# A change to a kernel

A Trainium2 kernel in raw Bass. Each change is traced through the code before it is run; then its result is given, and at the end why.

## The inputs

From the reference program:

~~~python
D_MODEL = 1024
BATCH = 1
SEQ = 256
DEPTH = 1
GRID_W = 64
N_META = 16
EPS = 1e-6
NA_HEADS = 8
NA_HEAD_DIM = 64
NA_WIDTH = NA_HEADS * NA_HEAD_DIM
NA_WIN_H = 8
NA_WIN_W = 16
HG_HEADS = 4
HG_DK = 128
HG_DV = 128
HG_KDIM = HG_HEADS * HG_DK
HG_VDIM = HG_HEADS * HG_DV
HG_CHUNK = 16
D_FF = 4 * D_MODEL
IN_SPLIT = (NA_WIDTH, NA_WIDTH, NA_WIDTH,
            HG_KDIM, HG_KDIM, HG_KDIM, HG_VDIM, HG_VDIM,
            D_MODEL, D_MODEL)
IN_COLS = sum(IN_SPLIT)
DEPTH_2 = 2
CHUNK = 64
POOL_WINDOWS = (2, 4, 8, 16)
POOL_GROUP = D_MODEL // 4
POOL_WIDTH = 4 * POOL_GROUP
SGU_LEN = 128
SGU_HEAD_DIM = 128
SGU_WIDTH = D_MODEL
SGU_HEADS = SGU_WIDTH // SGU_HEAD_DIM
GLA_HEADS = 4
GLA_KW = D_MODEL // 2
GLA_VW = D_MODEL
GLA_DK = GLA_KW // GLA_HEADS
GLA_DV = GLA_VW // GLA_HEADS
GLA_RANK = 16
GLA_TAU = 16.0
SB_HEAD_DIM = 128
SB_WIDTH = D_MODEL
SB_HEADS = SB_WIDTH // SB_HEAD_DIM
SB_QBLOCK = 128
EVEN_IN = sum(EVEN_SIZES)
ODD_IN = sum(ODD_SIZES)
N_ODD = DEPTH_2 // 2
def setup_inputs(seed=0):
    out = dict(first_inputs(seed))
    for name, value in second_inputs(seed + 1).items():
        if name != "x":
            out[name + "_2"] = value
    return out
def setup_inputs(seed=0):
    import zlib
    import numpy as np
    out = dict(_drawn_inputs(seed))
    spreads = {}
    factors = {'hg_norm': 3.026,
     'na_rpb': 6.484,
     'hg_lb_logits': 3.232,
     'pool_scale_2': 4.539,
     'sgu_norm_g_2': 8.0,
     'sgu_b_2': 3.517,
     'gla_gate_b_2': 7.006,
     'gla_norm_g_2': 8.0}
    for name, (base, spread) in spreads.items():
        noise = np.random.default_rng([zlib.crc32(name.encode()), seed]).standard_normal(out[name].shape)
        drawn = base * np.exp(spread * noise) if base else spread * noise
        out[name] = __import__('jax').numpy.asarray(drawn.astype(out[name].dtype))
    for name, factor in factors.items():
        out[name] = (out[name] * factor).astype(out[name].dtype)
    return out
~~~

## The kernel

This version passes the check below. Parts that the changes do not touch are left out, as marked.

~~~python
from contextlib import ExitStack
import numpy as np
import concourse.bass as bass
from concourse import mybir
F32 = mybir.dt.float32
F32R = mybir.dt.float32r
U8 = mybir.dt.uint8
ALU = mybir.AluOpType
ACT = mybir.ActivationFunctionType
AX = mybir.AxisListType
EPS = 1e-6
NRAW = 6
# ... lines 13 to 26 left out
    CCOLS[_n] = (sum(w for _, w in CCOLS.values()), _w)
NCST = sum(w for _, w in CCOLS.values())
def plan():
# ... lines 30 to 44 stand in the diff
    mat("w_o", 0, 1024)
    mat("w_up", 0, 1024)
    for g in range(4):
        if g > 0:
            mat("w_up", 1024 * g + 256, 1024 * g + 1024)
        if g < 3:
            mat("w_up", 1024 * g + 1024, 1024 * g + 1280)
# ... lines 52 to 58 stand in the diff
    mat("even_in", 1536, 2048)
    out.append(("m", "pool_w", 4, 4, 0, 256))
    mat("even_in", 4096, 5120)
    mat("even_out", 0, 1024)
# ... lines 63 to 69 stand in the diff
        mat("odd_in", 3088 + 256 * p, 3344 + 256 * p)
        mat("odd_in", 4112 + 256 * p, 4368 + 256 * p)
    mat("odd_out", 0, 1024)
    mat("odd_out", 0, 1024, k0=8)
# ... lines 74 to 83 left out
def flat(x):
    return x.rearrange("p a b -> p (a b)")
SHARED = {"gla_act": ("la", "decay", "glr", "go_ln", "go_rs", "go_sq"),
          "gla_dve": ("gla_at", "gla_inv", "gla_keys", "gla_q", "go_copy", "go_gated", "log_a", "lr_neg", "rest", "scan"),
          "gla_pool": ("at_zero", "far_s", "gla_far", "go_normed"),
          "recurrence_act": ("ro_ln", "ro_rs", "ro_sq", "at_meta", "at_off"),
          "recurrence_pool": ("fq", "hm", "hm_s"),
# ... lines 91 to 97 stand in the diff
class Counts:
    def __init__(self, sem):
        self.sem, self.sems, self.n, self.last, self.value, self.by = sem, {}, {}, {}, {}, {}
# ... lines 101 to 108 left out
    def up(self, name, *events):
        key = SHARE.get(name, name)
        assert self.by.setdefault(key, self.owner) == self.owner, name
        self.n[key] = self.last[name] = self.n.get(key, 0) + 1
        for ev in events:
            assert not self.known or self.value[name, ev] == self.n[key], (name, ev)
            self.value[name, ev] = self.n[key]
        return self.of(name), 1
    def at(self, name, event):
        return self.of(name), self.value[name, event] if self.known else self.value.get((name, event), 1)
    def now(self, name):
        return self.of(name), self.last[name]
    def second(self):
        self.n, self.last, self.known = {}, {}, True
# ... lines 123 to 128 left out
class Engine:
    def __init__(self, real):
        self.real, self.reached = real, {}
    def wait_ge(self, sem, value):
        if self.reached.get(sem.name, 0) < value:
            self.reached[sem.name] = value
            self.real.wait_ge(sem, value)
# ... lines 136 to 141 left out
    def activation(self, *a, **k):
        return self.real.activation(*a, **k)
    def copy(self, *a, **k):
        return self.real.copy(*a, **k)
# ... lines 146 to 161 left out
    def tensor_scalar(self, *a, **k):
        return self.real.tensor_scalar(*a, **k)
    def tensor_tensor(self, *a, **k):
        return self.real.tensor_tensor(*a, **k)
    def tensor_tensor_scan(self, *a, **k):
        return self.real.tensor_tensor_scan(*a, **k)
class Walk:
    def __init__(self, unit_of, feed, between):
        self.unit_of, self.feed, self.between = unit_of, feed, between
        self.side, self.steps, self.left = [], 1, set()
# ... lines 172 to 181 left out
    def drain(self):
        while self.side:
            self.once()
    def tiles(self, label, name, c0, c1, start, unit, leave, k0=0, nk=8, width=256, t0=0):
        nb, kn = width // 128, 8 if width == 128 else 4
        for n, col in enumerate(range(c0, c1, width)):
            tiles = [t0 + nb * n + b for b in range(nb)]
            start(tiles)
            for q in range(0, nk, kn):
                j = self.unit_of[name, k0 + q, col]
                self.feed(j)
                unit(j, q, kn, tiles)
                self.between()
                if q + kn < nk:
                    self.step()
            self.step()
# ... lines 198 to 211 stand in the diff
            self.left.add((label, col - c0))
class Feed:
# ... lines 214 to 232 left out
def nothing(*a):
    pass
def build(nc, ws, par, cst, msk, xt, biasd, late, bsd, wtd, crd, out):
# ... lines 236 to 239 left out
    with ExitStack() as ctx:
# ... lines 241 to 245 left out
        up, at, now = c.up, c.at, c.now
# ... lines 247 to 275 left out
        fb = sbt(ph1, "fb", [128, 4, 256])
        kb = sbt(ph1, "kb", [128, 4, 256])
# ... lines 278 to 288 left out
        sP = [sbt(pna, f"sP{i}", [128, 272]) for i in range(4)]
        PT = [sbt(pna, f"PT{i}", [128, 2, 256]) for i in range(2)]
        PTm = [sbt(pna, f"PTm{i}", [16, 256]) for i in range(2)]
        nmr = [sbt(pna, f"nm{i}", [128, 3]) for i in range(4)]
# ... lines 293 to 311 left out
        B0h, B0l, B1h, B1l = (in_rows(x, 256) for x in (*B0s, *B1s))
        F0h, F0l, F1h, F1l = (in_rows(x, 264) for x in (*B0s, *B1s))
        B0, B1, F0, F1 = (B0h, B0l), (B1h, B1l), (F0h, F0l), (F1h, F1l)
        XA = (XAh[:, :, 16:272], XAl[:, :, 16:272])
# ... lines 316 to 329 left out
        gb = sbt(ph3, "gb", [128, 8, 256])
        vn = sbt(ph3, "vn", [128, 2, 1024])
        ss = sbt(ph3, "ss", [128, 2, 8])
# ... lines 333 to 342 left out
        gv = sbt(pgl, "gv", [128, 2, 1024])
# ... lines 344 to 363 left out
        def bk(*key):
            return banks[bank_of[key]] if c.known or key in bank_of else banks[0]
        ALONE = ("k", "zf", "a", "qk", "glr")
        def tile(label, t, n=256):
# ... lines 368 to 382 left out
        def wide(x, g):
            return x[:, 2 * g:2 * g + 2, :]
# ... lines 385 to 399 left out
        def half(j):
            n = j % NSPLIT
            o = 32 if n % 2 != streams(j) else 0
            return wh[:, n, o:o + 1024], wl[:, n, o:o + 1024]
# ... lines 404 to 457 left out
        def tensor_program(e):
# ... lines 459 to 464 left out
            class Banks:
                def __init__(self, base):
                    self.base, self.freed, self.i = base, [()] * 4, 0
                def take(self, *key):
                    while self.freed[self.i % 4] is None:
                        self.i += 1
                    n = self.i % 4
                    self.i += 1
                    for event in self.freed[n]:
                        e.wait_ge(*at(*event))
                    self.freed[n] = None
                    bank_of[key] = self.base + n
                    return banks[self.base + n]
                def give(self, key, *events):
                    self.freed[bank_of[key] - self.base] = events
            main, side = Banks(0), Banks(4)
            def three(dst, a, b, first, last, low_first):
                for n, (i, j) in enumerate([(1, 0), (0, 0), (0, 1)] if low_first else [(0, 1), (0, 0), (1, 0)]):
                    m = e.matmul(dst, a[i], b[j], start=first and n == 0, stop=last and n == 2)
                return m
            def t_tiles(label, name, c0, c1, X, ready, freed, k0=0, nk=8, n0=0, n1=256, width=256, xk=0, t0=0,
                        ring_of=lambda t: main):
                if label not in ALONE:
                    t_pairs(label, name, c0, c1, X, ready, freed, main, k0, t0, None, nk, n0, xk)
                    return
                def start(tiles):
                    for t in tiles:
                        ring_of(t).take(label, t)
                def unit(j, q, kn, tiles):
                    e.wait_ge(*low_at(j))
                    hi, lo = (x.rearrange("p (k n) -> p k n", n=width) for x in half(j))
                    for k in range(kn):
                        for event in ready(xk + q + k):
                            e.wait_ge(*at(*event))
                        for b, t in enumerate(tiles):
                            s = slice(128 * b, 128 * b + 128)
                            last = q + k == nk - 1
                            m = three(bk(label, t)[:, 0:n1 - n0], (hi[:, k, s], lo[:, k, s]),
                                      (X[0][:, xk + q + k, n0:n1], X[1][:, xk + q + k, n0:n1]),
                                      q + k == 0, last, True)
                            ends = [(label, t)] * last + [("unit", j)] * (k == kn - 1 and b == len(tiles) - 1)
                            if ends:
                                m.then_inc(*up("mm", *ends))
                def leave(tiles):
                    for t in tiles:
                        ring_of(t).give((label, t), *freed(t))
                w.tiles(label, name, c0, c1, start, unit, leave, k0, nk, width, t0)
# ... lines 512 to 514 left out
            def t_pairs(label, name, c0, c1, X, ready, freed, ring, k0=0, t0=0, group=None, nk=8, n0=0, xk=0):
                base = label if group is None else label[:-1]
                opens, ends = group in (None, 0), group in (None, 3)
# ... lines 518 to 520 left out
                def unit(j, q, kn, tiles):
                    e.wait_ge(*low_at(j))
                    hi, lo = (x.rearrange("p (k n) -> p k n", n=256) for x in half(j))
                    for k in range(4):
                        for event in ready(xk + q + k):
                            e.wait_ge(*at(*event))
                        for b, t in enumerate(tiles):
                            s = slice(128 * b, 128 * b + 128)
                            m = three(tile(label, t), (hi[:, k, s], lo[:, k, s]),
                                      (X[0][:, xk + q + k, n0:n0 + 256], X[1][:, xk + q + k, n0:n0 + 256]),
                                      opens and q + k == 0 and b == 0, ends and q + k == nk - 1 and b == 1, True)
                    m.then_inc(*up("mm", *[("unit", j)] + [(label, t) for t in tiles] * (q + 4 == nk)))
                def leave(tiles):
                    if ends:
                        ring.give((base, tiles[0] // 2), *[event for t in tiles for event in freed(t)])
                w.tiles(label, name, c0, c1, start, unit, leave, k0, nk, t0=t0)
            def t_rows(label, name, c0, c1, X, ready, freed, tokens):
# ... lines 538 to 555 stand in the diff
                    for b in range(len(tokens)):
                        main.give((label, col, b), *freed(b, col))
                w.rows(label, name, c0, c1, start, unit, leave)
# ... lines 559 to 567 left out
            def square_sums(site, last, *freed):
                todo = [(5,), (6, 7)]
                def go():
                    if todo and last in w.left:
                        for k in todo.pop(0):
                            square_sum(site, k, *freed)
                sums.append(go)
# ... lines 575 to 579 left out
            def X_of(site):
                return lambda k: (("xa_high", (site, k)), ("xa_low", (site, k)))
            X, XM = XA, (XAh, XAl)
# ... lines 583 to 595 left out
            def attention():
                for s in range(10):
                    if s < 8:
                        po = 64 * (s % 2)
# ... lines 600 to 607 left out
                    if 1 <= s <= 8:
                        for t in range(2):
                            ps = side.take("turn", s - 1, t)
                            S = sP[(2 * (s - 1) + t) % 4]
                            e.wait_ge(*at("prob", (s - 1, t)))
# ... lines 613 to 616 left out
                            e.transpose(ps[0:16, 256:384], S[:, 0:16], cst_("ident")).then_inc(
                                *up("turn", (s - 1, t)))
                            side.give(("turn", s - 1, t), ("turned", (s - 1, t)))
                            yield
# ... lines 621 to 644 stand in the diff
                yield
                def levels(g):
                    for b in LEVELS:
# ... lines 648 to 661 left out
                        else:
                            for hh in range(2):
                                y = q_[:, 2 * g + hh, :] if b == 0 else Yl[g][:, hh, :]
                                for t in range(2):
                                    c0 = 256 * hh + 128 * t
# ... lines 667 to 669 left out
                            side.give(("level", g, b), ("at_off", g) if b == 128 else ("at_diag", (g, b)))
                        m.then_inc(*up("level", (g, b)))
                yield from in_turn(levels(0), levels(1))
                for hh in range(4):
# ... lines 674 to 680 stand in the diff
                    e.matmul(ps[:, 0:256], iM[:, 128 * hh:128 * hh + 128], ATm[:, hh, :], start=False,
                             stop=True).then_inc(*up("ro", hh))
                    side.give(("ro", hh), ("ro_copy", hh))
# ... lines 684 to 697 left out
            t_rows("i", "w_in", 3072, 3584, XM, X_of("mix"), lambda b, col: [("i", (col, b))], (0, 16, 144))
            def g20_free(t):
                return [("silu", ("g", t)) if t < 4 else ("tanh", ("gate", t))]
            t_tiles("g20", "w_in", 3584, 5632, X, X_of("mix"), g20_free)
# ... lines 702 to 708 stand in the diff
            square_sums("mlp", ("o", 7), ("rs", "mlp"))
            t_pairs("o", "w_o", 0, 1024, XA, lambda k: [("x2_high", k), ("x2_low", k)], lambda t: [("h_o", t)], main)
            def up_tiles(g, c0, c1, t0=0):
                t_pairs(f"up{g}", "w_up", 1024 * g + c0, 1024 * g + c1, B1, unnormed("mlp"),
# ... lines 713 to 727 left out
            def pool_side():
                for g in range(4):
                    for _ in range(2 + g // 2):
# ... lines 731 to 737 stand in the diff
                hi, lo = (x.rearrange("p (k n) -> p k n", n=256) for x in half(j))
                for t in range(4 * n, 4 * n + 4):
# ... lines 740 to 749 left out
                    if t % 2:
                        m.then_inc(*up("mm", ("pw", t - 1), ("pw", t), *[("unit", j)] * (t % 4 == 3)))
# ... lines 752 to 771 left out
            t_tiles("gb", "even_in", 4096, 5120, X, X_of("even"), lambda t: [("silu", ("gb", t))])
# ... lines 773 to 791 left out
            def gla():
                for _ in range(5):
                    yield
                for hh in range(4):
# ... lines 796 to 798 left out
                    for n in range(4):
                        po, co = 64 * (n % 2), 64 * (n // 2)
# ... lines 801 to 807 left out
                    side.give(("gs", hh), ("gla_at", hh))
                    yield
# ... lines 810 to 816 stand in the diff
                                 stop=False)
                        m = e.matmul(ps[:, 256 * v + 128:256 * v + 256], gv[:, 1, vs], At[hh % 2][:, 256:384],
# ... lines 819 to 838 left out
            t_tiles("glr", "odd_in", 2048, 2176, F0, unnormed("odd"), lambda t: [("glr_norm", 0)], n1=258,
                    width=128, ring_of=lambda t: side)
# ... lines 841 to 874 left out
                t_tiles(f"sq{p}", "odd_in", 2064 + 256 * p, 2320 + 256 * p, X, X_of("odd"),
                        lambda t: [("sb_q", 2 * p + t)])
                t_tiles(f"sk{p}", "odd_in", 3088 + 256 * p, 3344 + 256 * p, X, X_of("odd"),
                        lambda t: [("sb_k", 2 * p + t)])
# ... lines 879 to 889 left out
        def scalar_program(e):
# ... lines 891 to 908 left out
                def take(self):
                    while self.freed[self.i % len(self.freed)] is None:
                        self.i += 1
                    n = self.i % len(self.freed)
                    self.i += 1
                    for event in self.freed[n]:
                        e.wait_ge(*at(*event))
                    self.freed[n] = None
                    return n
                def give(self, n, *events):
                    self.freed[n] = events
            squares, thr = Ring(4), Ring(2)
            def tiles(label, name, c0, c1, leave, **k):
                w.tiles(label, name, c0, c1, nothing, nothing, leave, **k)
# ... lines 923 to 1007 left out
            def attention():
                for s in range(10):
                    if s < 8:
                        for t in range(2):
                            S, nm = sP[(2 * s + t) % 4], nmr[(2 * s + t) % 4]
                            e.wait_ge(*at("most", (s, t)))
                            e.activation(S[:, :], S[:, :], ACT.Exp, bias=nm[:, 0:1],
                                         accum_out=nm[:, 1:2]).then_inc(*up("exp", (s, t)))
                            yield
                    if 1 <= s <= 8:
                        hh = s - 1
                        for t in range(2):
                            ps = bk("turn", hh, t)
                            e.wait_ge(*at("turn", (hh, t)))
                            if hh >= 2:
                                e.wait_ge(*at("pv", hh - 2))
                            e.copy(PT[hh % 2][:, :, 128 * t:128 * t + 128],
                                   ps[:, 0:256].rearrange("p (a c) -> p a c", a=2))
                            e.copy(PTm[hh % 2][:, 128 * t:128 * t + 128],
# ... lines 1027 to 1061 stand in the diff
            def recurrence():
                yield
                def levels(g):
                    e.wait_ge(*at("gates", ("zb", 2 * g + 1)))
                    e.copy(SF[g][:, :, :], wide(ff, g))
                    e.copy(EP[g][:, :, :], wide(fb, g)).then_inc(*up("factors", g))
                    F_, B_, KF, KB = (wide(z, g) for z in (ff, fb, kf, kb))
                    last = None
                    for b in LEVELS:
# ... lines 1071 to 1084 left out
                        last = b
# ... lines 1086 to 1119 left out
            def g20(ts):
                for t in ts:
# ... lines 1122 to 1124 left out
                    dst = gna[:, t - 4, :] if t < 12 else ghg[:, t - 12, :]
# ... lines 1126 to 1213 left out
            def pool_side():
                for g in range(4):
                    for _ in range(2 + g // 2):
                        yield
                    for n in range(2):
                        e.wait_ge(*at("pf", g))
                        e.wait_ge(*at("mm", b_end["p"]))
                        e.copy(B1h[:, 2 * g + n, 0:256], pf[g % 2][:, n, :]).then_inc(*up("p_high", 2 * g + n))
            w.side.append(pool_side())
            def straight(label, dst):
# ... lines 1224 to 1238 stand in the diff
                for hh in range(8):
                    yield
            w.side.append(sgu())
            def ga_out(ts):
                if ts[0] == 0:
                    e.wait_ge(*at("vn_mean", 1))
                    e.activation(ss[:, :, 4:5], ss[:, :, 4:5], ACT.Ln, bias=EPS, scale=1.0 / 1024).then_inc(
                        *up("vn_rs", "ln"))
                    e.wait_ge(*now("vn_rs"))
                    e.activation(ss[:, :, 5:6], ss[:, :, 4:5], ACT.Exp, scale=-0.5).then_inc(*up("vn_rs", "rs"))
# ... lines 1249 to 1272 left out
            tiles("gb", "even_in", 4096, 5120, gb_out)
# ... lines 1274 to 1317 left out
            def gla():
# ... lines 1319 to 1352 left out
                for r in range(2):
# ... lines 1354 to 1356 left out
                    e.wait_ge(*now("go_ln"))
# ... lines 1358 to 1360 left out
                for j in range(8):
# ... lines 1362 to 1365 left out
                    e.copy(B0h[:, j, 0:256], oG[j // 2][:, 256 * (j % 2):256 * (j % 2) + 256]).then_inc(
                        *up("ya1_high", j))
                    yield
# ... lines 1369 to 1375 stand in the diff
            w.drain()
            w.steps = 1
            table(LN_SET)
            def breaking(hh):
# ... lines 1380 to 1383 left out
                e.copy(z[:, :], bk("sz", hh)[:, 0:384]).then_inc(*up("sb_z", hh))
                e.wait_ge(*now("sb_z"))
# ... lines 1386 to 1388 left out
                e.wait_ge(*now("sb_s"))
# ... lines 1390 to 1418 left out
                tiles(f"sq{p}", "odd_in", 2064 + 256 * p, 2320 + 256 * p, sb_to(f"sq{p}", qq, "sb_q", 128 ** -0.5))
                tiles(f"sk{p}", "odd_in", 3088 + 256 * p, 3344 + 256 * p, sb_to(f"sk{p}", kk, "sb_k", 1.0))
# ... lines 1421 to 1427 left out
        def vector_program(e):
            c.start("dve")
            feed = Feed(items)
            def feed_for(j):
                for i, u, it in feed.until(j + 1 + AHEAD):
                    if it[0] == "m":
                        e.wait_ge(*at("high", u))
                        hi, lo = half(u)
                        e.tensor_tensor(lo, slot(i), hi.bitcast(F32), ALU.subtract).then_inc(*up("low", u))
# ... lines 1437 to 1440 left out
                    e.scalar_tensor_tensor(slot(i), slot(i), 0.5, crow[:, :], ALU.mult, ALU.mult,
                                           accum_out=adaT[:, layer, t:t + 1]).then_inc(*up("ada", i))
# ... lines 1443 to 1463 left out
            def low(dst, v, high, name, event):
                e.wait_ge(*at(*high))
                e.tensor_tensor(dst[1], v, dst[0].bitcast(F32), ALU.subtract).then_inc(*up(name, event))
# ... lines 1467 to 1529 left out
            def tiles(label, name, c0, c1, leave, **k):
                w.tiles(label, name, c0, c1, nothing, nothing, leave, **k)
            def rows(label, name, c0, c1):
                w.rows(label, name, c0, c1, nothing, nothing, nothing)
# ... lines 1534 to 1566 left out
            e.wait_ge(*now("lb"))
            e.reciprocal(LB[3], LB[0]).then_inc(*up("lb", "recip"))
            e.wait_ge(*now("lb"))
            for i in (1, 2):
                e.tensor_tensor(LB[i], LB[i], LB[3], ALU.mult).then_inc(*up("lb", ("share", i)))
            e.wait_ge(*now("lb"))
            e.tensor_scalar(LB[4], LB[2], 0.25, None, ALU.mult).then_inc(*up("lb", "kc"))
            e.scalar_tensor_tensor(LB[0], LB[2], 0.5, LB[1], ALU.mult, ALU.add).then_inc(*up("lb", "fa"))
            e.tensor_scalar(LB[3], LB[2], 0.5, None, ALU.mult).then_inc(*up("lb", "fb"))
            e.wait_ge(*at("lb", "kc"))
            e.tensor_scalar(LB[5], LB[4], -1.0, None, ALU.mult).then_inc(*up("lb", "nkc"))
            def attention():
                def mask(hh):
                    e.wait_ge(one["bias"], 16)
# ... lines 1581 to 1596 stand in the diff
                        mask(s + 1)
# ... lines 1598 to 1603 stand in the diff
                            if s >= 2:
                                e.wait_ge(*at("turn", (s - 2, t)))
                            e.tensor_tensor(S[:, 16:272], ps[:, 16:272], bias[:, s, 128 - 128 * t:384 - 128 * t],
                                            ALU.add).then_inc(*up("score_grid", (s, t)))
                            e.tensor_copy(S[:, 0:16], ps[:, 0:16]).then_inc(*up("score", (s, t)))
                            e.wait_ge(*now("score_grid"))
# ... lines 1610 to 1631 stand in the diff
                    o = 16 if d == 0 else 0
                    for t in ts:
                        tt = th_of((label, t))
                        e.wait_ge(*at("tanh", (label, t)))
                        e.wait_ge(*at("lb", "nkc"))
                        todo = [(f_[:, t, :], tt[:, o:o + 256], "fb", "fa"), (k_[:, t, :], tt[:, o:o + 256], "nkc", "kc")]
                        if d == 0:
                            todo += [(fm[:, 0, t, :], tt[:, 0:16], "fb", "fa"), (fm[:, 1, t, :], tt[:, 0:16], "nkc", "kc")]
                        for dst, x, by, plus in todo:
# ... lines 1641 to 1649 stand in the diff
            e.tensor_copy(K8[:, :, :].rearrange("p l c -> p (l c)"), m32).then_inc(*up("masks", 0))
            e.wait_ge(*at("par", "c"))
            e.scalar_tensor_tensor(crow[:, :], flat(gna[:, 0:4, :]), 1.0, crow[:, :], ALU.add, ALU.mult).then_inc(
                *up("vs", "c"))
            def recurrence():
                yield
                def levels(g):
# ... lines 1657 to 1659 left out
                    for b in LEVELS:
                        if b == 0:
                            e.tensor_tensor(Xl[g][:, :, :], KF, KB, ALU.add).then_inc(*up("xl", g))
# ... lines 1663 to 1753 left out
            def up_low(g):
                def leave(ts):
                    for t in ts:
                        hi, lo = u_parts(g)
# ... lines 1758 to 1797 left out
            def pool_side():
                for g in range(4):
# ... lines 1800 to 1808 left out
                    e.wait_ge(*now("pf_s"))
# ... lines 1810 to 1812 left out
                    e.wait_ge(*now("pf_s"))
# ... lines 1814 to 1818 left out
            w.side.append(pool_side())
            rows("vn", "even_in", 2048, 3072)
# ... lines 1821 to 1830 stand in the diff
                    name + "_low", j)
            def sgu():
                for hh in range(8):
                    e.wait_ge(*at("sgu", hh))
                    e.wait_ge(one["bS"], 16)
                    e.scalar_tensor_tensor(
                        uT[:, hh, 16:272].rearrange("p (a c) -> p a c", a=2),
                        bk("sgu", hh)[:, 0:256].rearrange("p (a c) -> p a c", a=2), par_("sgu_g", hh),
                        bc(bS[:, hh, :], [[0, 2], [1, 128]]), ALU.mult, ALU.add).then_inc(*up("sgu_z", hh))
# ... lines 1840 to 1883 left out
            tiles("gb", "even_in", 4096, 5120, gb_out)
# ... lines 1885 to 2027 left out
                e.tensor_tensor(z[:, :], bk("after", hh)[:, 0:384], z[:, :], ALU.add).then_inc(*up("sb_sum", hh))
# ... lines 2029 to 2043 left out
                tiles(f"sq{p}", "odd_in", 2064 + 256 * p, 2320 + 256 * p, nothing)
                tiles(f"sk{p}", "odd_in", 3088 + 256 * p, 3344 + 256 * p, nothing)
# ... lines 2046 to 2060 left out
        def gpsimd_program(e):
            c.start("pool")
            w = Walk(unit_of, nothing, nothing)
            def tiles(label, name, c0, c1, leave=nothing, **k):
                w.tiles(label, name, c0, c1, nothing, nothing, leave, **k)
            def rows(label, name, c0, c1):
                w.rows(label, name, c0, c1, nothing, nothing, nothing)
            def squares(*sites):
                def leave(ts):
                    for site in sites:
                        for t in ts:
                            if 1 <= t < 6:
                                a, b = sq_of(site, 0), sq_of(site, t)
                                e.wait_ge(*at("sq", (site, t)))
                                if t > 1:
                                    e.wait_ge(*at("sq_add", (site, t - 1)))
                                e.tensor_tensor(a[:, 0:256], a[:, 0:256], b[:, 0:256], ALU.add).then_inc(
                                    *up("sq_add", (site, t)))
# ... lines 2079 to 2089 stand in the diff
                for s in range(14, -1, -1):
                    e.wait_ge(*now("hm_s"))
                    e.tensor_tensor(Hm[:, :, s:s + 1], Hm[:, :, s + 1:s + 2], fm[:, 0, :, s + 1:s + 2],
                                    ALU.mult).then_inc(*up("hm_s", s))
                e.wait_ge(*now("hm_s"))
                e.tensor_tensor(Hm[:, :, :], Hm[:, :, :], fm[:, 1, :, :], ALU.mult).then_inc(*up("hm", 0))
                yield
                def levels(g):
# ... lines 2098 to 2101 left out
                    e.tensor_tensor(F_, F_, wide(q_, g), ALU.mult).then_inc(*up("fq", (g, 0)))
                    e.tensor_tensor(B_, B_, wide(q_, g), ALU.mult).then_inc(*up("fq", (g, 1)))
                    last = None
                    for b in LEVELS:
# ... lines 2106 to 2116 left out
                        last = b
# ... lines 2118 to 2153 left out
            def pool_side():
                for g in range(4):
# ... lines 2156 to 2158 left out
                    e.wait_ge(*now("pad"))
                    for n in range(g + 1):
                        o = (s1, s2)[n % 2]
                        if n:
                            e.wait_ge(*now("window"))
                        elif g:
                            e.wait_ge(*at("pf_s", (g - 1, 1)))
                        e.tensor_tensor(o[:, :, 16:272], cur[:, :, 16:272], cur[:, :, 16 - sh:272 - sh],
                                        ALU.add).then_inc(*up("window", (g, n)))
                        cur, sh = o, 2 * sh
# ... lines 2169 to 2175 stand in the diff
            tiles("u", "even_in", 1536, 2048, t0=4)
            w.drain()
            tiles("gb", "even_in", 4096, 5120)
            tiles("eo0", "even_out", 0, 1024)
            tiles("eo1", "even_out", 0, 1024, squares("odd"), k0=8)
            def gla():
                def far(g):
# ... lines 2183 to 2187 left out
                    e.wait_ge(*at("decay", ("ends", g)))
# ... lines 2189 to 2222 left out
                tiles(f"sq{p}", "odd_in", 2064 + 256 * p, 2320 + 256 * p)
                tiles(f"sk{p}", "odd_in", 3088 + 256 * p, 3344 + 256 * p)
# ... lines 2225 to 2265 left out
    col, w = i[:, None] % 64, np.arange(64)[None, :]
# ... lines 2267 to 2323 left out
~~~

## The check

Each version is built for the chip and then run in the instruction-level simulator with its race detector on. The run must end, and the outputs must be finite and agree with the reference within bounds. A version can fail by a data race, a semaphore race, a deadlock, NaN or inf, wrong values, a read of memory that it has not written, or a refusal by the build. The simulator fills memory that was never written with NaN and refuses most reads of bytes that still belong to an earlier tile.

## Change 1, to the kernel above

~~~diff
--- before.py
+++ after.py
@@ -30,15 +30,15 @@
     out = []
     def mat(name, c0, c1, k0=0, nk=8, w=256):
         for c in range(c0, c1, w):
-            for k in range(k0, k0 + nk, 4):
-                out.append(("m", name, k, 4, c, w))
+            for k in range(k0, k0 + nk, 1024 // w):
+                out.append(("m", name, k, 1024 // w, c, w))
     mat("w_in", 512, 1024)
     mat("w_in", 0, 512)
-    mat("w_in", 1024, 1536)
+    mat("w_in", 1024, 1536, w=512)
     mat("w_in", 2048, 2560)
     mat("w_in", 2560, 3072)
     mat("w_in", 1536, 2048)
-    mat("w_in", 3072, 3584)
+    mat("w_in", 3072, 3584, w=512)
     mat("w_in", 3584, 6144)
     mat("w_na_out", 0, 1024, nk=4)
     mat("w_hg_out", 0, 1024, nk=4)
@@ -52,7 +52,7 @@
         mat("w_down", 0, 1024, k0=8 * g)
     first = len(out)
     mat("even_in", 0, 1024)
-    mat("even_in", 2048, 3072)
+    mat("even_in", 2048, 3072, w=512)
     mat("even_in", 3072, 4096)
     mat("even_in", 1024, 1536)
     out.append(("m", "pool_w", 0, 4, 0, 256))
@@ -63,7 +63,7 @@
     mat("even_out", 0, 1024, k0=8)
     out.append(("m", "odd_in", 0, 8, 2048, 128))
     mat("odd_in", 0, 1024)
-    mat("odd_in", 1024, 2048)
+    mat("odd_in", 1024, 2048, w=512)
     mat("odd_in", 5136, 7184)
     for p in range(4):
         mat("odd_in", 2064 + 256 * p, 2320 + 256 * p)
@@ -91,7 +91,7 @@
           "breaking_act": ("sb_s", "sb_v", "sb_w", "sb_z"),
           "breaking_dve": ("sb_l", "sb_masked", "sb_plus", "sb_sum"),
           "setup_dve": ("lb", "vs", "masks", "gain"),
-          "attention_dve": ("most", "prob", "score", "score_grid", "share"),
+          "attention_dve": ("most", "score", "score_grid", "share"),
           "sgu_act": ("vn_rs", "vn_sum"),
           "sgu_dve": ("vn_mean", "vn_norm", "sgu_z", "zu")}
 SHARE = {n: k for k, names in SHARED.items() for n in names}
@@ -198,14 +198,16 @@
             leave(tiles)
             self.left |= {(label, t) for t in tiles}
     def rows(self, label, name, c0, c1, start, unit, leave):
-        for col in range(c0, c1, 256):
+        width = min(512, c1 - c0)
+        kn = 1024 // width
+        for col in range(c0, c1, width):
             start(col - c0)
-            for q in (0, 4):
+            for q in range(0, 8, kn):
                 j = self.unit_of[name, q, col]
                 self.feed(j)
-                unit(j, q, 4, col - c0)
+                unit(j, q, kn, width, col - c0)
                 self.between()
-                if q == 0:
+                if q + kn < 8:
                     self.step()
             self.step()
             leave(col - c0)
@@ -538,18 +540,18 @@
                 def start(col):
                     for b in range(len(tokens)):
                         main.take(label, col, b)
-                def unit(j, q, kn, col):
+                def unit(j, q, kn, width, col):
                     e.wait_ge(*low_at(j))
-                    hi, lo = (x.rearrange("p (k n) -> p k n", n=256) for x in half(j))
+                    hi, lo = (x.rearrange("p (k n) -> p k n", n=width) for x in half(j))
                     for b, t in enumerate(tokens):
-                        for k in range(4):
+                        for k in range(kn):
                             for event in ready(q + k):
                                 e.wait_ge(*at(*event))
                             last = q + k == 7
-                            m = three(bk(label, col, b)[:, 0:256],
+                            m = three(bk(label, col, b)[:, 0:width],
                                       (X[0][:, q + k, t:t + 128], X[1][:, q + k, t:t + 128]),
                                       (hi[:, k, :], lo[:, k, :]), q + k == 0, last, False)
-                            ends = [(label, col, b)] * last + [("unit", j)] * (k == 3 and b == len(tokens) - 1)
+                            ends = [(label, col, b)] * last + [("unit", j)] * (k == kn - 1 and b == len(tokens) - 1)
                             if ends:
                                 m.then_inc(*up("mm", *ends))
                 def leave(col):
@@ -621,24 +623,25 @@
                     if s >= 2:
                         hh = s - 2
                         po = 64 * (hh % 2)
-                        ps = side.take("pv", hh)
-                        o = ps[po:po + 64, 0:256]
+                        if hh % 2 == 0:
+                            side.take("pv", hh // 2)
+                        o = bk("pv", hh // 2)[po:po + 64, 0:256]
                         e.wait_ge(*at("turned", (hh, 1)))
-                        e.wait_ge(*at("v", (256 * (hh // 4), 2)))
+                        e.wait_ge(*at("v", (0, 2)))
                         for r in range(2):
                             e.matmul(o, vN[:, r, 64 * hh:64 * hh + 64], PT[hh % 2][:, r, :], start=r == 0, stop=False)
                         e.matmul(o, vM[:, 64 * hh:64 * hh + 64], PTm[hh % 2][:, :], start=False,
                                  stop=True).then_inc(*up("pv", hh))
-                        if hh:
-                            side.give(("pv", hh - 1), ("na_high", hh - 1), ("na_low", hh - 1))
+                        if hh % 2:
+                            side.give(("pv", hh // 2), ("na_high", hh // 2), ("na_low", hh // 2))
                         yield
-                side.give(("pv", 7), ("na_high", 7), ("na_low", 7))
             w.side.append(attention())
+            w.steps = 2
+            t_rows("v", "w_in", 1024, 1536, XM, X_of("mix"), lambda b, col: [("v", (col, b))], (0, 16, 144))
             w.steps = 3
-            t_rows("v", "w_in", 1024, 1536, XM, X_of("mix"), lambda b, col: [("v", (col, b))], (0, 16, 144))
             t_tiles("zf", "w_in", 2048, 2560, XM, X_of("mix"), lambda t: [("tanh", ("zf", t))], n1=272)
+            t_tiles("zb", "w_in", 2560, 3072, X, X_of("mix"), lambda t: [("tanh", ("zb", t))])
             w.steps = 2
-            t_tiles("zb", "w_in", 2560, 3072, X, X_of("mix"), lambda t: [("tanh", ("zb", t))])
             t_tiles("qh", "w_in", 1536, 2048, X, X_of("mix"), lambda t: [("silu", ("qh", t))])
             w.drain()
             def recurrence():
@@ -674,7 +677,7 @@
                     ps = side.take("ro", hh)
                     e.wait_ge(*at("at_diag", (hh // 2, 64)))
                     e.wait_ge(*at("at_meta", hh // 2))
-                    e.wait_ge(*at("i", (256 * (hh // 2), 2)))
+                    e.wait_ge(*at("i", (0, 2)))
                     for t in range(2):
                         e.matmul(ps[:, 0:256], iN[:, t, 128 * hh:128 * hh + 128], AT[:, hh, 256 * t:256 * t + 256],
                                  start=t == 0, stop=False)
@@ -702,7 +705,7 @@
             w.steps = 2
             t_tiles("g20", "w_in", 5632, 6144, X, X_of("mix"), g20_free, t0=16)
             t_tiles("na", "w_na_out", 0, 1024, (B0h, B0l),
-                    lambda k: [("na_high", 2 * k + 1), ("na_low", 2 * k + 1)], lambda t: [("na_mix", t)], nk=4)
+                    lambda k: [("na_high", k), ("na_low", k)], lambda t: [("na_mix", t)], nk=4)
             w.drain()
             t_tiles("hg", "w_hg_out", 0, 1024, (B0h, B0l),
                     lambda k: [("hg_high", k - 4), ("hg_low", k - 4)], lambda t: [("hg_mix", t)], nk=4, xk=4)
@@ -731,7 +734,7 @@
                         yield
             w.side.append(pool_side())
             t_rows("vn", "even_in", 2048, 3072, X, X_of("even"), lambda b, col: [("vn", (col, b))], (0, 128))
-            square_sums("fin", ("vn", 768), ("rs", "fin"))
+            square_sums("fin", ("vn", 512), ("rs", "fin"))
             def pool_product(n):
                 j = unit_of["pool_w", 4 * n, 0]
                 e.wait_ge(*low_at(j))
@@ -810,7 +813,7 @@
                     yield
                     ps = side.take("go", hh)
                     e.wait_ge(*at("gla_at", hh))
-                    e.wait_ge(*at("gv", (256 * hh, 1)))
+                    e.wait_ge(*at("gv", (512 * (hh // 2), 1)))
                     for v in range(2):
                         vs = slice(256 * hh + 128 * v, 256 * hh + 128 * v + 128)
                         e.matmul(ps[:, 256 * v:256 * v + 256], gv[:, 0, vs], At[hh % 2][:, 0:256], start=True,
@@ -1027,35 +1030,35 @@
                                    ps[0:16, 256:384]).then_inc(*up("turned", (hh, t)))
                             yield
                     if s >= 2:
-                        hh = s - 2
-                        po = 64 * (hh % 2)
-                        e.wait_ge(*at("pv", hh))
-                        e.copy(B0h[po:po + 64, hh // 2, 0:256], bk("pv", hh)[po:po + 64, 0:256]).then_inc(
-                            *up("na_high", hh))
+                        if s % 2:
+                            p = s // 2 - 1
+                            e.wait_ge(*at("pv", s - 2))
+                            e.copy(B0h[:, p, :], bk("pv", p)[:, 0:256]).then_inc(*up("na_high", p))
                         yield
             def meta_rows(label, N, M):
                 def leave(col):
                     for b in range(3):
-                        d, n = (M[:, col:col + 256], 16) if b == 0 else (N[:, b - 1, col:col + 256], 128)
+                        d, n = (M[:, :], 16) if b == 0 else (N[:, b - 1, :], 128)
                         e.wait_ge(*at("mm", (label, col, b)))
-                        e.copy(d, bk(label, col, b)[0:n, 0:256]).then_inc(*up(label, (col, b)))
+                        e.copy(d, bk(label, col, b)[0:n, :]).then_inc(*up(label, (col, b)))
                 return leave
             def rows(label, name, c0, c1, leave):
                 w.rows(label, name, c0, c1, nothing, nothing, leave)
             w.side.append(attention())
-            w.steps = 3
+            w.steps = 2
             rows("v", "w_in", 1024, 1536, meta_rows("v", vN, vM))
             def forget(label, N):
                 def leave(ts):
                     for t in ts:
                         thr.give(tanh_of(label, t, tile(label, t, N), (label, t)), ("gates", (label, t)))
                 return leave
+            w.steps = 3
             tiles("zf", "w_in", 2048, 2560, forget("zf", 272))
+            tiles("zb", "w_in", 2560, 3072, forget("zb", 256))
             w.steps = 2
-            tiles("zb", "w_in", 2560, 3072, forget("zb", 256))
             tiles("qh", "w_in", 1536, 2048, silu("qh"))
             w.drain()
-            e.wait_ge(*at("na_low", 7))
+            e.wait_ge(*at("na_low", 3))
             e.dma_start(m32, msk).then_inc(one["msk"], 16)
             e.wait_ge(one["crow"], 16)
             e.activation(flat(gna[:, 0:4, :]), crow[:, :], ACT.Tanh, scale=0.5).then_inc(*up("par", "c"))
@@ -1224,15 +1227,15 @@
                 def leave(col):
                     for b in range(2):
                         e.wait_ge(*at("mm", (label, col, b)))
-                        e.copy(dst(col, b), bk(label, col, b)[:, 0:256]).then_inc(*up(label, (col, b)))
+                        e.copy(dst(col, b), bk(label, col, b)[:, :]).then_inc(*up(label, (col, b)))
                 return leave
             def vn_out(col):
-                straight("vn", lambda col, b: vn[:, b, col:col + 256])(col)
+                straight("vn", lambda col, b: vn[:, b, col:col + 512])(col)
                 for b in range(2):
                     e.wait_ge(*at("vn", (col, b)))
-                    e.activation(gb[:, b, :], vn[:, b, col:col + 256], ACT.Square,
-                                 accum_out=ss[:, b, col // 256:col // 256 + 1]).then_inc(*up("vn_sum", (b, col)))
-                for t in (col // 128, col // 128 + 1):
+                    e.activation(flat(wide(gb, b)), vn[:, b, col:col + 512], ACT.Square,
+                                 accum_out=ss[:, b, col // 512:col // 512 + 1]).then_inc(*up("vn_sum", (b, col)))
+                for t in range(col // 128, col // 128 + 4):
                     square("fin", t, ("h_down", t))
             rows("vn", "even_in", 2048, 3072, vn_out)
             def sgu():
@@ -1369,7 +1372,7 @@
             w.side += [odd_first(), gla()]
             tiles("glr", "odd_in", 2048, 2176, nothing, width=128)
             tiles("qk", "odd_in", 0, 1024, nothing)
-            rows("gv", "odd_in", 1024, 2048, straight("gv", lambda col, b: gv[:, b, col:col + 256]))
+            rows("gv", "odd_in", 1024, 2048, straight("gv", lambda col, b: gv[:, b, col:col + 512]))
             table(EXP_SET)
             w.steps = 2
             tiles("gcd", "odd_in", 5136, 7184, silu("gcd"))
@@ -1581,16 +1584,12 @@
                     e.wait_ge(one["cst"], 16)
                     b = bias[:, hh, :].rearrange("p (e w) -> p e w", w=64)
                     e.tensor_tensor(b, b, bc(cst_("negwin"), [[0, 6], [1, 64]]), ALU.add).then_inc(*up("bias", hh))
-                def norm(hh, t):
-                    S, nm = sP[(2 * hh + t) % 4], nmr[(2 * hh + t) % 4]
+                def share(hh, t):
+                    nm = nmr[(2 * hh + t) % 4]
                     e.wait_ge(*at("exp", (hh, t)))
                     e.reciprocal(nm[:, 2:3], nm[:, 1:2]).then_inc(*up("share", (hh, t)))
-                    e.wait_ge(*now("share"))
-                    e.tensor_scalar(S[:, :], S[:, :], nm[:, 2:3], None, ALU.mult).then_inc(*up("prob", (hh, t)))
-                def na_low(hh):
-                    po = 64 * (hh % 2)
-                    low((B0h[po:po + 64, hh // 2, 0:256], B0l[po:po + 64, hh // 2, 0:256]),
-                        bk("pv", hh)[po:po + 64, 0:256], ("na_high", hh), "na_low", hh)
+                def na_low(p):
+                    low((B0h[:, p, :], B0l[:, p, :]), bk("pv", p)[:, 0:256], ("na_high", p), "na_low", p)
                 mask(0)
                 for s in range(10):
                     if s < 7:
@@ -1598,6 +1597,8 @@
                     if s < 8:
                         for t in range(2):
                             n = 2 * s + t
+                            if s > 0:
+                                share(s - 1, t)
                             S, nm, ps = sP[n % 4], nmr[n % 4], bk("qk", s, t)
                             e.wait_ge(*at("qk", (s, t)))
                             e.wait_ge(*at("bias", s))
@@ -1610,22 +1611,20 @@
                             e.wait_ge(*now("score"))
                             e.tensor_reduce(nm[:, 0:1], S[:, :], AX.X, ALU.max, negate=True).then_inc(
                                 *up("most", (s, t)))
-                            if s > 0:
-                                norm(s - 1, t)
                             yield
                     if s == 8:
-                        norm(7, 0)
-                        norm(7, 1)
+                        share(7, 0)
+                        share(7, 1)
                     if 1 <= s <= 8:
                         for t in range(2):
                             yield
                     if s >= 2:
-                        if s >= 3:
-                            na_low(s - 3)
+                        if s % 2 == 0 and s > 2:
+                            na_low(s // 2 - 2)
                         yield
-                na_low(7)
+                na_low(3)
             w.side.append(attention())
-            w.steps = 3
+            w.steps = 2
             rows("v", "w_in", 1024, 1536)
             def gates(label, d, f_, k_):
                 def leave(ts):
@@ -1641,9 +1640,10 @@
                             x = e.tensor_scalar(dst, x, lbc(by, d, t), lbc(plus, d, t), ALU.mult, ALU.add)
                         x.then_inc(*up("gates", (label, t)))
                 return leave
+            w.steps = 3
             tiles("zf", "w_in", 2048, 2560, gates("zf", 0, ff, kf))
+            tiles("zb", "w_in", 2560, 3072, gates("zb", 1, fb, kb))
             w.steps = 2
-            tiles("zb", "w_in", 2560, 3072, gates("zb", 1, fb, kb))
             tiles("qh", "w_in", 1536, 2048, silu("qh", lambda t: q_[:, t, :]))
             w.drain()
             e.wait_ge(one["msk"], 16)
@@ -1821,10 +1821,8 @@
             e.wait_ge(one["wT"], 16)
             e.tensor_tensor(wT[:, :, :], wT[:, :, :], bc(cst_("tril"), [[0, 8], [1, 128]]), ALU.mult).then_inc(
                 *up("wT", 0))
-            e.wait_ge(*at("vn_sum", (1, 768)))
-            e.tensor_tensor(ss[:, :, 6:8], ss[:, :, 0:2], ss[:, :, 2:4], ALU.add).then_inc(*up("vn_mean", 0))
-            e.wait_ge(*now("vn_mean"))
-            e.tensor_tensor(ss[:, :, 4:5], ss[:, :, 6:7], ss[:, :, 7:8], ALU.add).then_inc(*up("vn_mean", 1))
+            e.wait_ge(*at("vn_sum", (1, 512)))
+            e.tensor_tensor(ss[:, :, 4:5], ss[:, :, 0:1], ss[:, :, 1:2], ALU.add).then_inc(*up("vn_mean", 1))
             def late(name, j, n):
                 hi, lo = (B0, B1)[n]
                 low((hi[:, j, 0:256], lo[:, j, 0:256]), vt_of(name, j)[:, 0:256], (name + "_high", j),
@@ -2079,11 +2077,35 @@
                 return leave
             tiles("k", "w_in", 512, 1024)
             tiles("q", "w_in", 0, 512)
+            def attention():
+                def norm(hh, t):
+                    S, nm = sP[(2 * hh + t) % 4], nmr[(2 * hh + t) % 4]
+                    e.wait_ge(*at("share", (hh, t)))
+                    e.tensor_scalar(S[:, :], S[:, :], nm[:, 2:3], None, ALU.mult).then_inc(*up("prob", (hh, t)))
+                for s in range(10):
+                    if s < 8:
+                        for t in range(2):
+                            if s > 0:
+                                norm(s - 1, t)
+                            yield
+                    if s == 8:
+                        norm(7, 0)
+                        norm(7, 1)
+                    if 1 <= s <= 8:
+                        for t in range(2):
+                            yield
+                    if s >= 2:
+                        yield
+            w.side.append(attention())
+            w.steps = 2
             rows("v", "w_in", 1024, 1536)
+            w.steps = 3
             tiles("zf", "w_in", 2048, 2560)
             tiles("zb", "w_in", 2560, 3072)
+            w.steps = 2
             tiles("qh", "w_in", 1536, 2048)
-            e.wait_ge(*at("na_low", 7))
+            w.drain()
+            e.wait_ge(*at("na_low", 3))
             def recurrence():
                 e.wait_ge(*at("gates", ("zf", 3)))
                 e.memset(Hm[:, :, 15:16], 1.0).then_inc(*up("hm_s", 15))
@@ -2169,7 +2191,7 @@
                     for _ in range(2 + g // 2):
                         yield
             w.side.append(pool_side())
-            w.rows("vn", "even_in", 2048, 3072, nothing, nothing, lambda col: squares("fin")((col // 128, col // 128 + 1)))
+            w.rows("vn", "even_in", 2048, 3072, nothing, nothing, lambda col: squares("fin")(range(col // 128, col // 128 + 4)))
             w.side.append(scaled(8))
             tiles("ga", "even_in", 3072, 4096)
             tiles("u", "even_in", 1024, 1536)
~~~

### Trace

1. The diff, in order.
- `mat` takes `w=512`: k step and k count become 1024 // w. It is used for w_in 1024 and 3072, even_in 2048 and odd_in 1024.
- SHARED loses "prob" from `attention_dve`.
- `Walk.rows` walks blocks of min(512, c1 - c0) columns with kn = 1024 // width, so kn = 2 for 512 columns.
- `t_rows` uses `width` columns of a bank, the full 512 for v, i, vn and gv.
- Tensor `attention`: one side bank "pv" holds two heads, and "v" is read as (0, 2). `w.steps` becomes 2 for v, 3 for zf and zb, 2 for qh.
- "i", "na_high"/"na_low", "gv" and "vn" event keys are renumbered.
- Scalar: `na_high` per pair, wider evacuations, squares into two `gb` rows, the same `w.steps`.
- Vector: `norm` becomes `share`, `na_low` is per pair and later, and the vn sum shrinks to one add.
- Gpsimd: a new attention walk multiplies the probabilities, then drains and waits `na_low` 3. The vn leave covers four tiles.

2. Do the weight units still match? `mat("w_in", 1024, 1536, w=512)` gives c = 1024 and k = 0, 2, 4, 6, so four items, as before (two columns by two). `rows` asks `self.unit_of[name, q, col]` with width = min(512, 512) = 512, kn = 2, q = 0, 2, 4, 6. The keys agree. For even_in 2048..3072, cols are 2048 and 2560, four units each. A unit is 2 * 512 = 1024 elements, the size of `half(j)`. How the feed DMA forms the item is in left-out lines.

3. Is a 512-wide matmul legal? 512 fp32 fill one 2 KiB bank, the limit in the Trainium skill's PSUM page. `last = q + k == 7` is met at q = 6, k = 1, and `("unit", j)` at k == kn - 1. v takes three main banks of four for its single column; vn takes two per column and gives them in `leave`. Closed.

4. Event keys. rows labels use col - c0: v and i have only 0, so `("v", (0, 2))` and `("i", (0, 2))` exist. gv has 0 and 512; head 3 reads columns 768..1023 and waits (512, 1). vn ends at 512, matching `("vn", 512)` and `vn_sum (1, 512)`. The sums for columns 0 and 512 go to ss 0 and 1, which the single add reads. Before, four columns filled 0..3. The numbers are consistent.

5. Squares into `flat(wide(gb, b))`: rows 0..1 for b = 0 and 2..3 for b = 1, 512 values, matching vn's 512. gb is scratch at that point in the old lines too.

6. Two heads in one PSUM bank: head 2p writes partitions 0..63, head 2p + 1 writes 64..127. The second head's `start=r == 0` clears only the quadrants written, as the skill's PSUM page states, so head 2p survives. The scalar copy waits `pv` s - 2 = 2p + 1 (s = 3 gives pv 1). No engine reads the bank between the heads.

7. Gpsimd `norm`: SBUF operands only, `nm[:, 2:3]` awaited through `share`; `prob` now has Pool as its sole owner and is out of the DVE group, so the `self.by` assertion holds. Overwriting S for head s waits `turn` (s - 2, t), which follows `prob` (s - 2, t). Ordered.

8. Now the side ring. When is the pair's bank freed? Tensor: `side.give(("pv", hh // 2), ("na_high", hh // 2), ("na_low", hh // 2))` at hh = 1, s = 3. Vector: `if s % 2 == 0 and s > 2: na_low(s // 2 - 2)`, so `na_low(0)` stands at the end of s = 4. In the old code `na_low(s - 3)` stood in the same slice of the generator as the give.

9. Ring trips, counting from bank 0, with qk and turn taken and given within their slices (the qk lines are left out; the readers use `bk("qk", s, t)`).
- s=0: qk 0, 1.
- s=1: qk 2, 3, turn 0, 1.
- s=2: qk 2, 3, turn 0, 1, pv pair 0 on bank 2, held.
- s=3: qk 3, 0, turn 1, then bank 2 is None and skipped, turn on 3; pv of head 1 in bank 2, then give.
- s=4: qk(4,0) on 0, qk(4,1) on 1, turn(3,0) on bank 2.
`take` waits for each event in `self.freed[n]`, hence for na_low 0, before turn(3,0). The starting offset does not matter: with nothing held, s = 4 makes four takes over four banks before its pv, so one of them must meet the pair's bank.

10. Can the vector engine reach `na_low(0)` while the tensor engine stands there? Yields number the slices: s=0 is 1-2, s=1 is 3-6, s=2 is 7-11, s=3 is 12-16, s=4 is 17-21. turn(3,0) is slice 19, turn(3,1) slice 20, na_low(0) slice 21. The `step` body is left out, but `steps` slices per step gives v 4*2 = 8, zf 4*3 = 12, zb 12, qh 8, total 40, exactly the generator's 40 slices; the old 12 + 12 + 8 + 8 is 40 as well. So zf's steps hold slices 9-11, 12-14, 15-17, 18-20, and slice 21 opens zb's first step.

11. What lies between 20 and 21 on the vector queue? `tiles` does `self.step()` then `leave(tiles)`: the leave for zf tiles 2 and 3, `gates`, with `e.wait_ge(*at("tanh", (label, t)))`. That tanh comes from the scalar engine's `forget` leave, also after slice 20. In slices 19 and 20 the scalar program does `e.wait_ge(*at("turn", (hh, t)))` with hh = 3.

12. So three queues close a ring:
- tensor at turn(3,0) waits for na_low(0);
- vector, ahead of na_low(0), waits for tanh zf 2;
- scalar, ahead of that tanh, waits for turn(3,0).
None of these instructions can be passed by a later one: scalar and vector queues are strict FIFO in the skill, and each program's wait stands in front of the rest. If the ring offset put the bank at turn(3,1), the same ring closes through slice 20; at qk(4,t), vector itself waits for qk(4,t) before na_low(0).

13. Would the old order escape? There pv 0 was given at s = 3, and na_low(0) sat in slice 16, before any s = 4 take, with no scalar turn wait between. The difference is the delay of na_low by a full s.

14. Remaining places. `na` reads `("na_high", k)`, k = 0..3, matching pairs. Gpsimd's `w.drain()` then `na_low` 3 is reachable only if attention ends. These add no earlier fault.

15. Weighing: legality, keys and PSUM sharing hold. The cycle of steps 9 to 12 does not depend on timing and is met during the zf tiles, long before any output. One unseen link is `step`, whose count the total of 40 supports; the qk lines of step 9 are another. Forecast: the run stops with tensor, scalar and vector waiting on each other.

Verdict before the run: it deadlocks (chance of passing: 8 in 100).

### Result

The version deadlocked.

~~~text
DeadlockException: Deadlock detected!
simulate(): machine quiescent with 29 timeline(s) still parked — deadlock:
  core 0 I-10061: parked on SemWait { wait: SyncWait { sync_type: semaphore, id: 139, ant_name: Some("s_tanh"), wait_mode: sem_ge_imm, wait_value: Some(3), wait_reg: None }, receive_overhead_ns: 7 }
  core 0 I-103: parked on SemWait { wait: SyncWait { sync_type: semaphore, id: 119, ant_name: Some("s_low"), wait_mode: sem_ge_imm, wait_value: Some(20), wait_reg: None }, receive_overhead_ns: 0 }
  core 0 I-1165: parked on SemWait { wait: SyncWait { sync_type: semaphore, id: 138, ant_name: Some("s_na_low"), wait_mode: sem_ge_imm, wait_value: Some(1), wait_reg: None }, receive_overhead_ns: 12 }
  core 0 I-11908: parked on SemWait { wait: SyncWait { sync_type: semaphore, id: 131, ant_name: Some("s_attention_dve"), wait_mode: sem_ge_imm, wait_value: Some(39), wait_reg: None }, receive_overhead_ns: 35 }
[cut]
~~~

## Trying a fix

Steps 8 to 12 found it: `s_na_low` 1 is `na_low` 0, `s_tanh` 3 likely zf tile 2. `s_attention_dve` 39, recounted, is share (4, 0), awaited by Pool's `norm` behind that cycle. The repair runs each `na_low` in the slice of its bank's give.

~~~diff
--- before.py
+++ after.py
@@ -1620,8 +1620,7 @@
                             yield
                     if s >= 2:
-                        if s % 2 == 0 and s > 2:
-                            na_low(s // 2 - 2)
+                        if s % 2:
+                            na_low(s // 2 - 1)
                         yield
-                na_low(3)
             w.side.append(attention())
             w.steps = 2
~~~

`na_low` 0 to 3 now stand at s = 3, 5, 7, 9, slices 16, 26, 36 and 40, each waiting only for `na_high` and `pv` of its own slice. Every later take finds its release ahead of it. The order of events stays. A hidden second fault remains possible: the wider gv column is finished later, and the left-out slices of `gla` decide whether its first head waits too early. That risk is moderate. Chance of passing: 80 in 100.

The patched version passed the check.

The pass confirms that `na_low` in slices 16, 26, 36 and 40 breaks the cycle, and that no second fault, the feared `gv` wait included, shows in the check; nothing ran on a chip. This cures the fault. It gives up the change's delay of the subtraction by one `s`, while the paired banks and Pool's `norm` stay. The worry over `gla` was a guess at left-out lines. No other printed place needs mending.

## Why change 1 failed

The rule comes from the code: a wait stands ahead of everything later in its own program. A bank's release must therefore be issued, on every queue that takes part, before any wait that depends on the next take of that bank. Before the change, `na_low(s - 3)` in the give's own slice protected these lines. A chip would hang too: the cycle lies in the programs' own waits, and ScalarE and VectorE queues are strict FIFO.

The trace in hindsight. The trace's forecast was right. Steps 9 to 12 decided it and hold. The vector generator recounts to 2 + 4 + 6 * 5 + 3 + 1 = 40 slices, and the zf steps hold 9 to 20. The parked waits fit the count of `steps` slices per step that step 10 assumed for `step`. The meeting place turn(3,0) rested on left-out qk lines, as step 9 said, and the shown message does not name it. The patched version's pass agrees that the place of `na_low` was the fault, and with it the feed's handling of wider items, left open in step 2, went through the check.

To carry over. When a change moves an event that a bank's release waits for to a later place in an interleaved walk, count the slices of each program and check that the event stands, on its own queue, ahead of every wait that depends, directly or through other engines, on the next take of that bank.
